# A change to a kernel

A Trainium2 kernel in Tile. Each change is traced through the code before it is run; then its result is given, and at the end why.

## The inputs

From the reference program:

~~~python
D_MODEL = 1024
BATCH = 1
SEQ = 256
DEPTH = 2
CTX_LEN = 256
GRID_W = 64
RMS_EPS = 1e-6
HEAD_DIM = 64
N_Q_HEADS = 8
N_KV_HEADS = 2
Q_PER_KV = N_Q_HEADS // N_KV_HEADS
ATTN_W = N_Q_HEADS * HEAD_DIM
KV_W = N_KV_HEADS * HEAD_DIM
Q_BLOCK = 128
ROPE_THETA = 10000.0
HYENA_W = 256
HYENA_ORDER = 2
HYENA_BANDS = 16
HYENA_POS_DIM = 1 + 2 * HYENA_BANDS
HYENA_HIDDEN = 64
HYENA_INNER = 2
HYENA_FILTER_OUT = HYENA_ORDER * 2 * HYENA_W
HYENA_DECAY_TARGET = 1e-2
HYENA_FAST_PCT = 0.3
HYENA_SLOW_PCT = 1.5
HYENA_MIN_DECAY = -math.log(HYENA_DECAY_TARGET) / HYENA_SLOW_PCT
HYENA_MAX_DECAY = -math.log(HYENA_DECAY_TARGET) / HYENA_FAST_PCT
POOL_W = 256
POOL_WINDOWS = (2, 4, 8, 16)
POOL_GROUP_W = POOL_W // len(POOL_WINDOWS)
GMLP_W = 256
GMLP_CHUNK = 128
GMLP_GROUPS = 4
GMLP_GROUP_W = GMLP_W // GMLP_GROUPS
N_BRANCH = 4
FFN_HIDDEN = ((8 * D_MODEL // 3 + 255) // 256) * 256
Q_OFF = 0
K_OFF = Q_OFF + ATTN_W
V_OFF = K_OFF + KV_W
HY_OFF = V_OFF + KV_W
~~~

The reference program's inputs, by name, type and shape:

~~~text
x: float32 [1, 256, 1024]
c: float32 [1, 1024]
ctx: float32 [1, 256, 1024]
c_ctx: float32 [1024]
w_mod: float32 [2, 1024, 6144]
b_mod: float32 [2, 6144]
norm1_w: float32 [2, 1024]
norm2_w: float32 [2, 1024]
w_in: float32 [2, 1024, 6400]
q_norm_w: float32 [2, 64]
k_norm_w: float32 [2, 64]
hy_conv_w: float32 [2, 3, 768]
hy_conv_b: float32 [2, 768]
hy_w1: float32 [2, 33, 64]
hy_b1: float32 [2, 64]
hy_w2: float32 [2, 2, 64, 64]
hy_b2: float32 [2, 2, 64]
hy_w3: float32 [2, 64, 1024]
hy_freq: float32 [2, 64]
hy_decay: float32 [2, 1024]
hy_skip: float32 [2, 2, 256]
pool_w: float32 [2, 4, 64, 64]
pool_scale: float32 [2, 256]
gm_norm_w: float32 [2, 256]
gm_ws: float32 [2, 4, 128, 128]
gm_bs: float32 [2, 4, 128]
w_br_attn: float32 [2, 512, 1024]
w_br_hyena: float32 [2, 256, 1024]
w_br_pool: float32 [2, 256, 1024]
w_br_gmlp: float32 [2, 256, 1024]
w_out: float32 [2, 1024, 1024]
ffn_w_gate: float32 [2, 1024, 2816]
ffn_w_up: float32 [2, 1024, 2816]
ffn_w_down: float32 [2, 2816, 1024]
final_norm_w: float32 [1024]
~~~

## The kernel

This version passes the check below. Parts that the changes do not touch are left out, as marked.

~~~python
import math
from collections import deque
from contextlib import ExitStack
import numpy as np
import concourse.bass as bass
import concourse.tile as tile
from concourse import mybir
from concourse._compat import with_exitstack
F32 = mybir.dt.float32
F32R = mybir.dt.float32r
BF16 = mybir.dt.bfloat16
AF = mybir.ActivationFunctionType
ALU = mybir.AluOpType
AX = mybir.AxisListType
P = 128
D = 1024
KT = D // P
DEPTH = 2
NCTX = 256
NX = 256
NTOK = NCTX + NX
HEADS = 8
HD = 64
FFN = 2816
NF = FFN // P
NFH = NF // 2
EPS = 1e-6
UNIT = 8 * P
TWO_PI_A = 6.28125
TWO_PI_B = float(np.float32(2 * math.pi - 6.28125))
TWO_PI_C = float(2 * math.pi - 6.28125 - float(np.float32(2 * math.pi - 6.28125)))
MAGIC = 12582912.0
TB = 41
KEEP = ("dft_f", "dft_i")
WB = (5, 4, 4)
LOOK = 2
LOADAT = (4, 6)
BUB = (4, 1)
REST = 1
HRATE = (1.0, 1.0)
QRATE = (1.4, 1.3)
ARATE = (0.7, 1.4)
QN = (3, 4)
LAG = (1, 2)
FIRST = [(0, i) for i in range(8)]
TILES0 = [(0, i) for i in (*range(16, 24), *range(24, 40), *range(44, 48))]
TILES1 = [(1, i) for i in (*range(16), *range(20, 24), *range(24, 40), *range(44, 48))]
MODT = FIRST + TILES0 + TILES1
CHUNKS = ((0, 2), (0, 3), (0, 10), (1, 4), (1, 10))
def f32(ap):
    return ap.bitcast(F32)
def unit_order():
    def mix(units, tiles):
        r, n = [], 0
        for i, u in enumerate(units):
            r.append(u)
            while n * len(units) < (i + 1) * len(tiles):
                r.append(("w_t", MODT.index(tiles[n])))
                n += 1
        return r
    o = []
    for l in range(DEPTH):
        def gates(b, js):
            return [(n, l, j + (10 + b * KT if n == "w_nar" else 0)) for j in js for n in ("w_nar", f"w_br{b}")]
        o += [("w_wide", l, 0, u) for u in range(4)]
        o += [("w_nar", l, i) for i in range(10)]
        mid = gates(3, range(KT)) + [("w_wide", l, 1, u) for u in range(4)]
        mid += gates(2, range(KT)) + gates(1, range(KT)) + gates(0, range(KT))
        if l == 0:
            mid = mix(mid, TILES0)
        o += mid
        o += [("w_out", l, j) for j in range(KT)]
        ff = []
        for half in range(2):
            ff += [("w_ff", l, i, half * NFH + f) for f in range(NFH) for i in range(2)]
            ff += [("w_dn", l, half, u) for u in range(NFH)]
        if l == 0:
            ff = ff[:3] + mix(ff[3:-2], TILES1) + ff[-2:]
        o += ff
    return o
@with_exitstack
def trunk_kernel(ctx: ExitStack, tc: tile.TileContext, I, out: bass.AP):
    nc = tc.nc
    V, S, G, T, SY = nc.vector, nc.scalar, nc.gpsimd, nc.tensor, nc.sync
    cp = ctx.enter_context(tc.tile_pool(name="cp", bufs=1))
    xp = ctx.enter_context(tc.tile_pool(name="xp", bufs=1))
    wp = ctx.enter_context(tc.tile_pool(name="wp", bufs=3))
    tp = ctx.enter_context(tc.tile_pool(name="tp", bufs=TB))
    sp = ctx.enter_context(tc.tile_pool(name="sp", bufs=8))
    pm = ctx.enter_context(tc.tile_pool(name="pm", bufs=4, space=bass.MemoryType.PSUM))
    ps = ctx.enter_context(tc.tile_pool(name="ps", bufs=4, space=bass.MemoryType.PSUM))
    cnt = [0]
    def nm(s):
        cnt[0] += 1
        return f"{s}_{cnt[0]}"
    def t2(dt=F32, s="t"):
        return tp.tile([P, 512], dt, tag="t2", name=nm(s))
    def bank(s="m"):
        return pm.tile([P, 512], F32, tag="m", name=nm("pm" + s))
    def side(s="s"):
        return ps.tile([P, 512], F32, tag="s", name=nm("ps" + s))
    def small(shape, dt=F32, s="sm", bufs=None):
        return sp.tile(shape, dt, tag=s, name=nm(s), bufs=bufs)
    def const(name, shape, dt=F32):
        return cp.tile(shape, dt, tag=name, name=name)
    def load_const(name, shape):
        t = const(name, shape)
        SY.dma_start(out=t, in_=I[name])
        return t
    def split(hi, lo, src):
        S.copy(hi, src)
        V.tensor_sub(lo, src, f32(hi))
    order = unit_order()
    count = {"load": 0, "split": 0, "use": 0, "look": 0}
    raws, ready, later = {}, {}, []
    def load_next():
        i = count["load"]
        if i < len(order):
            count["load"] += 1
            src = I[order[i][0]][order[i][1:]]
            n = src.shape[-1]
            raw = wp.tile([P, UNIT], F32, tag="raw", bufs=WB[0], name=nm("raw"))
            SY.dma_start(out=raw[:, :n], in_=src)
            raws[i] = raw, n
    def split_next(rest=None):
        i = count["split"]
        if i < len(order):
            count["split"] += 1
            raw, n = raws.pop(i)
            if order[i][0] == "w_t":
                mod_tile(raw, order[i][1])
                ready[i] = None
            else:
                hi = wp.tile([P, UNIT], F32R, tag="whi", bufs=WB[1], name=nm("whi"))
                lo = wp.tile([P, UNIT], F32R, tag="wlo", bufs=WB[2], name=nm("wlo"))
                S.copy(hi[:, :n], raw[:, :n])
                def low():
                    V.tensor_sub(lo[:, :n], raw[:, :n], f32(hi[:, :n]))
                if rest is None:
                    low()
                else:
                    rest.append(low)
                ready[i] = hi, lo
            load_next()
    def take():
        i = count["use"]
        while count["split"] <= i:
            split_next()
        count["use"] += 1
        return ready.pop(i)
    def unit(*key):
        while order[count["use"]][0] == "w_t":
            take()
        assert order[count["use"]] == key, (order[count["use"]], key)
        return take()
    def flush():
        fs = later[:]
        later.clear()
        for f in fs:
            f()
    def done():
        while count["split"] < min(count["use"] + count["look"], len(order)):
            split_next()
        flush()
    def mm3(o, wh, wl, xh, xl, first, last):
        T.matmul(o, lhsT=wh, rhs=xh, start=first, stop=False)
        T.matmul(o, lhsT=wh, rhs=xl, start=False, stop=False)
        T.matmul(o, lhsT=wl, rhs=xh, start=False, stop=last)
    pa = load_const("pack_a", [P, 280])
    ccT = pa[:, 0:16].rearrange("p (k c) -> p k c", c=2)
    bmod = pa[:, 16:112].rearrange("p (l c) -> p l c", c=48)
    nw = pa[:, 112:152].rearrange("p (l c) -> p l c", c=KT)
    ident = pa[:, 152:280]
    pb = const("pack_b", [P, 1286])
# ... lines 175 to 184 left out
    V.memset(halfexp, -0.5)
    csf = const("csf", [P, KT, 32])
    V.memset(csf, 0.0)
    S.activation(csf[:, :, 0:2], ccT, AF.Silu)
    cb = const("cb", [P, 2, D])
    junk = const("junk", [P, D], BF16)
    def silu_rows():
        for s in range(2):
            for h in range(2):
                o = bank("cb")
                for k in range(4):
                    kt = 4 * h + k
                    T.matmul(
                        o[:, k * P : k * P + P], lhsT=csf[:, kt, s : s + 1].to_broadcast([P, P]), rhs=ident,
                        start=True, stop=True,
                    )
                (S.copy if h else V.tensor_copy)(cb[:, s, h * 512 : h * 512 + 512], o)
    mod = [const(f"mod{l}", [P, 48, 2]) for l in range(DEPTH)]
    amod = {(l, w): const(f"amod{l}{w}", [P, KT, 2]) for l in range(DEPTH) for w in range(2)}
    mod_bank = {}
    def mod_tile(raw, n):
        l, i = MODT[n]
        for s in range(2):
            V.tensor_tensor_reduce(
                out=junk, in0=raw, in1=cb[:, s, :], scale=1.0, scalar=bmod[:, l, i : i + 1],
                op0=ALU.mult, op1=ALU.add, accum_out=mod[l][:, i, s : s + 1],
            )
        if i in (15, 39):
            w = i // 24
            V.scalar_tensor_tensor(
                amod[l, w], mod[l][:, i - 7 : i + 1, :], 1.0,
                nw[:, 2 * l + w, :].unsqueeze(2).to_broadcast([P, KT, 2]), op0=ALU.add, op1=ALU.mult,
            )
    def mod_tail(l, c):
        o = mod_bank.pop((l, c))
        tr = t2(s="modt")[:32]
        V.transpose(tr, o[:32])
        trv = tr.rearrange("p (j q r) -> p j q r", q=4, r=32)
        for q in range(4):
            rows = slice(32 * q, 32 * q + 32)
            V.tensor_add(
                mod[l][rows, 4 * c : 4 * c + 4, :], trv[:, :, q, 0:2],
                bmod[rows, l, 4 * c : 4 * c + 4].unsqueeze(2).to_broadcast([32, 4, 2]),
            )
    whole = deque()
    def whole_load(l, c):
        for kt in range(KT):
            raw = t2(s="raw")
            k = kt % 2
            SY.dma_start(out=raw, in_=I["w_mod"][CHUNKS.index((l, c)), kt // 2][:, k * 512 : k * 512 + 512])
            whole.append((l, c, kt, raw))
    def whole_mods(n):
        for _ in range(min(n, len(whole))):
            l, c, kt, raw = whole.popleft()
            if kt == 0:
                mod_bank[l, c] = side("mod")
            T.matmul(mod_bank[l, c][:32], lhsT=csf[:, kt, :], rhs=raw, start=(kt == 0), stop=(kt == 7))
            if kt == 7:
                mod_tail(l, c)
    early = {}
    scale_bank = {}
    def early_load(g, u):
        raw = t2(s="raw")
        src = I["w_mod"][CHUNKS.index((0, 2 + g // 2)), u].rearrange("p (k n) -> p k n", k=2)
        h = (g % 2) * 256
        SY.dma_start(out=raw.rearrange("p (k n) -> p k n", k=2), in_=src[:, :, h : h + 256])
        early[g, u] = raw
    def shift_load(i):
        raw = wp.tile([P, UNIT], F32, tag="raw", bufs=WB[0], name=nm("raw"))
        SY.dma_start(out=raw, in_=I["w_t"][i])
        early["shift", i] = raw
    def shift(i):
        mod_tile(early.pop(("shift", i)), i)
    def early_mod(g, us=range(4)):
        if g not in scale_bank:
            scale_bank[g] = side("mod")
        o = scale_bank[g][:32, :256]
        for u in us:
            raw = early.pop((g, u))
            for k in range(2):
                kt = 2 * u + k
                T.matmul(
                    o, lhsT=csf[:, kt, :], rhs=raw[:, k * 256 : k * 256 + 256], start=(kt == 0), stop=(kt == 7)
                )
    def early_tail(g):
        o = scale_bank.pop(g)
        tr = t2(s="modt")[:32]
        V.transpose(tr[:, :256], o[:32, :256])
        trv = tr[:, :256].rearrange("p (j q r) -> p j q r", q=4, r=32)
        js = slice(2 * g, 2 * g + 2)
        m = mod[0][:, 8 + 2 * g : 10 + 2 * g, :]
        for q in range(4):
            rows = slice(32 * q, 32 * q + 32)
            b = bmod[rows, 0, 8 + 2 * g : 10 + 2 * g].unsqueeze(2).to_broadcast([32, 2, 2])
            V.tensor_add(m[rows], trv[:, :, q, 0:2], b)
        V.scalar_tensor_tensor(
            amod[0, 0][:, js, :], m, 1.0, nw[:, 0, js].unsqueeze(2).to_broadcast([P, 2, 2]), op0=ALU.add, op1=ALU.mult
        )
    def sumsq_add(x, acc, j, c0, c1):
        if j == 0:
            S.activation(acc[:, c0:c1], x[j][:, c0:c1], AF.Square)
        else:
            sq = t2(s="sq")
            S.activation(sq[:, c0:c1], x[j][:, c0:c1], AF.Square)
            V.tensor_add(acc[:, c0:c1], acc[:, c0:c1], sq[:, c0:c1])
    def last_sq(x, c0, c1):
        sq = t2(s="sq")
        S.activation(sq[:, c0:c1], x[KT - 1][:, c0:c1], AF.Square)
        return sq
    def rstd(sums, c0, c1):
        nt = (c1 - c0) // P
        o = bank("ss")
        for t in range(nt):
            sl = slice(c0 + t * P, c0 + t * P + P)
            for i, v in enumerate(sums):
                T.matmul(
                    o[:, t : t + 1], lhsT=v[:, sl], rhs=ones[:, 0:1], start=(i == 0), stop=(i == len(sums) - 1)
                )
        r = small([P, 4], F32, "rs")
        V.tensor_scalar(r[:, :nt], o[:, :nt], 1.0 / D, EPS, op0=ALU.mult, op1=ALU.add)
        r2 = small([P, 4], F32, "rs")
        G.tensor_tensor(r2[:, :nt], r[:, :nt], halfexp[:, :nt], op=ALU.pow)
        return r2
    def rstd_bcast(r2, c0, c1):
        nt = (c1 - c0) // P
        dg = t2(s="dg")
        dgv = dg.rearrange("p (t m) -> p t m", m=P)
        V.tensor_tensor(
            dgv[:, :nt],
            ident.unsqueeze(1).to_broadcast([P, nt, P]),
            r2[:, :nt].unsqueeze(2).to_broadcast([P, nt, P]),
            op=ALU.mult,
        )
        rb = side("rb")
        T.matmul(rb[:, c0:c1], lhsT=ones, rhs=dg[:, : c1 - c0], start=True, stop=True)
        return rb
    def norm_tiles(l, which, x, rb, c0, c1, js, between=None):
        a = amod[l, which]
        spans = [(max(c0, 256 * k), min(c1, 256 * k + 256), k) for k in range(2)]
        spans = [v for v in spans if v[0] < v[1]]
        sl = slice(c0, c1)
        prev = None
        for j in list(js) + [None]:
            if j is not None:
                t, h = t2(s="nt"), t2(s="nh")
                hi = xp.tile([P, NTOK], F32R, tag=f"hh{j}", name=nm("hh"))
                lo = xp.tile([P, NTOK], F32R, tag=f"hl{j}", name=nm("hl"))
                V.tensor_mul(t[:, sl], x[j][:, sl], rb[:, sl])
                for a0, a1, k in spans:
                    sh = mod[l][:, 24 * which + j, k : k + 1]
                    S.activation(h[:, a0:a1], t[:, a0:a1], AF.Identity, bias=sh, scale=a[:, j, k : k + 1])
                S.copy(hi[:, sl], h[:, sl])
            if prev is not None:
                ph, phi, plo = prev
                if between is not None:
                    between(0)
                V.tensor_sub(plo[:, sl], ph[:, sl], f32(phi[:, sl]))
                if between is not None:
                    between(1)
                yield phi, plo
            if j is not None:
                prev = (h, hi, lo)
    def sin_of(o, col):
# ... lines 348 to 360 left out
    def mlp_gen():
        o = side("f1")
        T.matmul(o[:, :256], lhsT=hy_w1, rhs=hy_zT, start=True, stop=True)
        h = sin_of(o[:, :256], 0)
        for i in range(2):
            yield
            o = side("f2")
            T.matmul(o[:, :256], lhsT=hy_w2[:, i, :], rhs=h[:, :256], start=True, stop=True)
            h = sin_of(o[:, :256], 1 + i)
        V.tensor_copy(hk, h[:, :256])
        yield
# ... lines 372 to 388 left out
    def spectra_gen(l):
# ... lines 390 to 419 left out
        SY.dma_start(out=skip, in_=I["hy_skip"][l].partition_broadcast(P))
        tot = side("tot")
        for p in range(2):
            T.matmul(tot, lhsT=ones, rhs=abs_[p], start=(p == 0), stop=(p == 1))
# ... lines 424 to 430 left out
        for k in range(2):
            parts = []
            for p in range(2):
                V.tensor_mul(sd[p][k], sd[p][k], rec)
                hi, lo = t2(F32R, "fh"), t2(F32R, "fl")
                split(hi, lo, sd[p][k])
                parts.append((hi, lo))
            if k == 0:
                yield
            for name, col, mat in (
                (("A0", 0, fwd), ("A1", 128, fwd)) if k == 0 else (("B0", 0, nyq), ("B1", 384, fwd), ("C0", 128, nyq))
            ):
                src = parts if name != "C0" else parts0
                o = side("sp")
                for p in range(2):
                    h, lo = mat[p]
                    mm3(o, h[:, col : col + P], lo[:, col : col + P], *src[p], p == 0, p == 1)
                t = t2(s="spec")
                if name in ("A0", "A1", "C0"):
                    V.tensor_add(t, o, skip)
                else:
                    S.copy(t, o)
                spec[name] = t
            parts0 = parts
    def narrow_gen(key, hs, CS):
        hi, lo = unit(*key)
        o = bank("n")
        for k in range(KT):
            if k == KT // 2:
                yield
            hh, hl = hs[k]
            mm3(o[:, CS], hi[:, k * P : k * P + P], lo[:, k * P : k * P + P], hh[:, CS], hl[:, CS], k == 0, k == 7)
        done()
        return o
    def narrow(key, hs, CS):
        g = narrow_gen(key, hs, CS)
        while True:
            try:
                next(g)
            except StopIteration as e:
                return e.value
    def k_major(keys, acts, CS):
        us = [unit(*key) for key in keys]
        os_ = [bank("k") for _ in keys]
        acts = iter(acts)
        got = []
        def mm(n, k):
            hi, lo = us[n]
            mm3(
                os_[n][:, CS], hi[:, k * P : k * P + P], lo[:, k * P : k * P + P],
                got[k][0][:, CS], got[k][1][:, CS], k == 0, k == 7,
            )
        for k in range(KT):
            got.append(next(acts))
            if k:
                whole_mods(REST)
            if k < 6:
                for n in range(len(keys)):
                    mm(n, k)
        for n in range(len(keys)):
            mm(n, 6)
            mm(n, 7)
            count["use"] += n + 1 - len(keys)
            done()
            count["use"] -= n + 1 - len(keys)
        return os_, got
    fill = deque()
    frac = [0.0]
    def pump(n):
        frac[0] += n
        while frac[0] >= 1.0 and fill:
            frac[0] -= 1.0
            try:
                next(fill[0])
            except StopIteration:
                fill.popleft()
        if not fill:
            frac[0] = 0.0
    def drain():
        while fill:
            pump(1)
    def fresh_x(js=range(KT)):
        r = []
        for j in js:
            t = t2(s="x")
            SY.dma_start(out=t, in_=I["xT"][:, j, :])
            r.append(t)
        return r
    def early_loads(g):
        for u in range(4):
            early_load(g, u)
        for i in range(2 * g, 2 * g + 2):
            shift_load(i)
    start = ExitStack()
    start.enter_context(tc.manual_schedule())
    x = fresh_x(range(4))
    for u in range(4):
        early_load(0, u)
    x += fresh_x(range(4, KT))
    for i in range(2):
        shift_load(i)
    load_next()
    early_loads(1)
    silu_rows()
    early_mod(0)
    acc = t2(s="acc")
    for j in range(KT):
        sumsq_add(x, acc, j, 0, NTOK)
    r2 = rstd([acc], 0, NTOK)
    early_tail(0)
    rb = rstd_bcast(r2, 0, NTOK)
    shift(0)
    shift(1)
    load_next()
    rest = []
    split_next(rest)
    for l in range(DEPTH):
        full = l == 0
        C0 = 0 if full else NCTX
        CS = slice(C0, NTOK)
        tts = range(4) if full else range(2, 4)
        halves = [0, 1] if full else [1]
        nh = len(halves)
        hs = []
        def wide_gen(w, tset, ncols):
            os_ = {t: bank("w") for t in tset}
            for u in range(4):
                hi, lo = unit("w_wide", l, w, u)
                for k in range(2):
                    kt = 2 * u + k
                    hh, hl = hs[kt]
                    for t in tset:
                        n = ncols(t)
                        wh, wl = hi[:, k * 512 : k * 512 + n], lo[:, k * 512 : k * 512 + n]
                        sl = slice(t * P, t * P + P)
                        T.matmul(os_[t][:, :n], lhsT=hh[:, sl], rhs=wh, start=(kt == 0), stop=False)
                        T.matmul(os_[t][:, :n], lhsT=hh[:, sl], rhs=wl, start=False, stop=False)
                        T.matmul(os_[t][:, :n], lhsT=hl[:, sl], rhs=wh, start=False, stop=(kt == 7))
                    if k:
                        done()
                    yield os_
        w0 = wide_gen(0, range(4), lambda t: 512 if t in tts else 256)
        if l == 0:
            todo = []
            def between(after):
                if not after:
                    while rest:
                        rest.pop()()
                    return
                for i in todo.pop(0) if todo else ():
                    shift(i)
            for g in range(4):
                if g < 2:
                    early_loads(g + 2)
                    load_next()
                elif g == 2:
                    SY.dma_start(out=pb, in_=I["pack_b"])
                if g:
                    split_next(rest)
                if g < 3:
                    todo = [[2 * g + 2], [2 * g + 3]]
                hs += norm_tiles(l, 0, x, rb, 0, NTOK, range(2 * g, 2 * g + 2), between)
                if g == 3:
                    count["look"] = LOOK
                os_ = next(w0)
                if g < 3:
                    early_mod(g + 1)
                    early_tail(g + 1)
                os_ = next(w0)
            start.close()
        else:
            for h in norm_tiles(l, 0, x, rb, 0, NTOK, range(KT)):
                hs.append(h)
                os_ = next(w0)
                whole_mods(REST)
        sg_ = spectra_gen(0) if l == 0 else iter(())
        kk = t2(s="kk").rearrange("p (t d) -> p t d", t=4)
        vst = small([P, 4, 2, P], F32R, "vst", 1)
        gv = [t2(s="gv") for _ in range(2)]
        for t in range(4):
            S.copy(kk[:, t, :], os_[t][:, 0:128])
            src = os_[t][:, 128:256].rearrange("p (g d) -> p g d", d=64)
            S.copy(vst[:, t, :, 0:64], src)
            if t in tts:
                S.copy(gv[t // 2][:, (t % 2) * 256 : (t % 2) * 256 + 256], os_[t][:, 256:])
            V.tensor_sub(vst[:, t, :, 64:128], src, f32(vst[:, t, :, 0:64]))
        gv = {t: gv[t // 2][:, (t % 2) * 256 : (t % 2) * 256 + 256] for t in tts}
        vec = sp.tile([P, 1434], F32, tag="vec", name=nm("vec"), bufs=1)
        SY.dma_start(out=vec, in_=I["vec"][l])
        cw = vec[:, 0:24].rearrange("p (a b) -> p a b", b=4)
        qkw = vec[:, 24:152].rearrange("p (a b) -> p a b", b=64)
# ... lines 622 to 627 left out
        for w in range(2):
            for i, (half, cs_) in enumerate(((0, 0), (1, 1), (0, 1), (1, 0))):
                G.tensor_mul(
                    rt[:, w, i],
                    rope[:, cs_],
                    qkw[:, w, 32 * half : 32 * half + 32].unsqueeze(1).to_broadcast([P, 2, 32]),
                )
        def qk_sums(src, nh_, bias):
            n = nh_ * 64
            sq = t2(s="sq")
            S.activation(sq[:, :n], src, AF.Square)
            ss = small([P, 8], F32, "ss")
            V.reduce_sum(ss[:, :nh_], sq[:, :n].rearrange("p (h d) -> p h d", d=64), axis=AX.X)
            V.tensor_scalar(ss[:, :nh_], ss[:, :nh_], bias[0], bias[1], op0=ALU.mult, op1=ALU.add)
            r = small([P, 8], F32, "ss")
            G.tensor_tensor(r[:, :nh_], ss[:, :nh_], halfexp[:, :nh_], op=ALU.pow)
            return r
        def qk_turn(src, r, nh_, w, t):
            n = nh_ * 64
            o = t2(s="qn")
            o3 = o[:, :n].rearrange("p (h d) -> p h d", d=64)
            V.tensor_mul(
                o3, src.rearrange("p (h d) -> p h d", d=64), r[:, :nh_].unsqueeze(2).to_broadcast([P, nh_, 64])
            )
            if t < 2:
                V.tensor_mul(o3, o3, qkw[:, w, :].unsqueeze(1).to_broadcast([P, nh_, 64]))
                return o
            z_ = t2(s="qr")
# ... lines 656 to 658 left out
            def tab(i):
                return rt[:, w, i, t - 2, :].unsqueeze(1).to_broadcast([P, nh_, 32])
            e, od = o3[:, :, 0:32], o3[:, :, 32:64]
            V.tensor_mul(z3[:, :, 0:32], e, tab(0))
# ... lines 663 to 762 left out
        def pool_out(i):
            o = side("pl")
            T.matmul(o[:, CS], lhsT=plw[:, i, :], rhs=pooled[i][:, CS], start=True, stop=True)
            y = t2(s="py")
            S.activation(y[:, CS], o[:, CS], AF.Copy, scale=pls[:, i : i + 1])
            hi, lo = t2(F32R, "plh"), t2(F32R, "pll")
            split(hi[:, CS], lo[:, CS], y[:, CS])
            br[6 + i] = (hi, lo)
# ... lines 771 to 816 left out
        merged = []
        def gates_gen(b, js, final=False):
            k0, k1 = ktb[b]
            nk = k1 - k0
            for j in js:
# ... lines 822 to 834 left out
                if first:
                    m[j] = t2(s="mg")
                def add(j=j, th=th, o=o, first=first):
                    dst = m[j] if first else th
                    V.scalar_tensor_tensor(dst[:, CS], th[:, CS], 1.0, o[:, CS], op0=ALU.add, op1=ALU.mult)
                    if not first:
                        V.tensor_add(m[j][:, CS], m[j][:, CS], th[:, CS])
                    if final:
                        h_, l_ = t2(F32R, "mgh"), t2(F32R, "mgl")
                        S.activation(h_[:, CS], m[j][:, CS], AF.Copy, scale=0.5)
                        V.scalar_tensor_tensor(
                            l_[:, CS], m[j][:, CS], 0.5, f32(h_[:, CS]), op0=ALU.mult, op1=ALU.subtract
                        )
                        merged.append((h_, l_))
                later.append(add)
                yield
        def pool_outs():
            pool_out(0)
            pool_out(1)
            yield
        def chain(*gens):
            for g in gens:
                yield from g
        for _ in chain(hyena_in_gen(), gm_gen(0), gm_gen(1), pool_gen(0), pool_gen(1)):
            next(sg_, None)
        for _ in sg_:
            pass
        def weave(a, b):
            for i, _ in enumerate(b):
                if i % 3 == 2:
                    next(a, None)
                yield
            yield from a
        fill.extend([weave(k_gen(), gates_gen(3, range(KT))), pool_outs()])
        spec = spectra[l]
        def hyena_gen():
            fwd = split_const("dft_f", 2)
            inv = split_const("dft_i", 2)
            def token_major(tiles, tt):
                o = side("tm")
                for s in halves:
                    for c in range(2):
                        T.transpose(
                            o[:, s * 256 + c * P : s * 256 + c * P + P],
                            tiles[c][:, s * 256 + tt * P : s * 256 + tt * P + P],
                            ident,
                        )
                return o
# ... lines 883 to 896 left out
            def seqs(t):
                return t.rearrange("p (s c) -> p s c", c=256)[:, halves[0] :, :]
            for od in range(2):
                def kb(name):
                    return spec[name][:, od * 256 : od * 256 + 256].unsqueeze(1).to_broadcast([P, nh, 256])
# ... lines 902 to 964 left out
        for _ in hyena_gen():
# ... lines 966 to 975 left out
        for _ in range(len(tts) + QN[l]):
# ... lines 977 to 992 left out
        def att_scale(e, den, nk):
            rd = small([P, 1], F32, "rd")
            V.reciprocal(rd, den)
            S.activation(e[:, :nk], e[:, :nk], AF.Copy, scale=rd)
# ... lines 997 to 1013 left out
        def att_values(hp, seq, b):
# ... lines 1015 to 1032 left out
            S.copy(bot[0:64, :], av[64:128, :])
            if hp not in ao:
                ao[hp] = t2(s="ao")
            for b_ in range(2):
# ... lines 1037 to 1047 left out
        es = {}
        for i in range(len(blocks) + LAG[l] + 2):
            if i < len(blocks):
                while 2 * blocks[i][0] not in qst:
                    next(qg)
                es[i] = att_scores(*blocks[i])
# ... lines 1054 to 1056 left out
            k = i - LAG[l]
            if 0 <= k < len(blocks):
                att_transpose(*blocks[k], es.pop(k)[0])
            if i < len(blocks):
                att_scale(*es[i])
            pump(rate)
            k -= 1
            if 0 <= k < len(blocks) and blocks[k][3] == 1:
                att_values(*blocks[k][:3])
        drain()
        for _ in gates_gen(0, range(KT), True):
            pass
        flush()
        def residual(o, j, gi):
            for k in halves:
                sl = slice(k * 256, k * 256 + 256)
                V.scalar_tensor_tensor(
                    x[j][:, sl], o[:, sl], mod[l][:, gi * 8 + j, k : k + 1], x[j][:, sl], op0=ALU.mult, op1=ALU.add
                )
        if l == 0:
            x = fresh_x()
        acc = t2(s="acc")
        os_, _ = k_major([("w_out", l, j) for j in range(3)], merged, CS)
        for j in range(KT):
            if j < 3:
                o = os_[j]
            else:
                o = narrow(("w_out", l, j), merged, CS)
            residual(o, j, 2)
            if j < KT - 1:
                sumsq_add(x, acc, j, C0, NTOK)
            if j == LOADAT[0]:
                whole_load(l, 10)
        last = last_sq(x, C0, NTOK)
        r2 = rstd([acc, last], C0, NTOK)
        whole_mods(BUB[0])
        rb = rstd_bcast(r2, C0, NTOK)
        whole_mods(BUB[1])
        pre, hs = k_major(
            [("w_ff", l, i % 2, i // 2) for i in range(3)], norm_tiles(l, 1, x, rb, C0, NTOK, range(KT)), CS
        )
        acc = t2(s="acc")
        xw, fin = {}, {}
        def final_weigh(j):
            xw[j] = t2(s="xw")
            S.activation(xw[j][:, CS], x[j][:, CS], AF.Copy, scale=nw[:, 2 * DEPTH, j : j + 1])
        def final_turn(j):
            for t in range(NX // P):
                if j % 4 == 0:
                    fin[t, j // 4] = side("fin")
                c = (j % 4) * P
                T.transpose(fin[t, j // 4][:, c : c + P], xw[j][:, C0 + t * P : C0 + t * P + P], ident)
        for half in range(2):
            hid = []
            for f in range(NFH):
                o12 = []
                sg = t2(s="sg")
                for i in range(2):
                    if pre:
                        o = pre.pop(0)
                    else:
                        o = narrow(("w_ff", l, i, half * NFH + f), hs, CS)
                    if i == 0:
# ... lines 1120 to 1122 left out
                S.copy(h_[:, CS], sg[:, CS])
                later.append(lambda l_=l_, sg=sg, h_=h_: V.tensor_sub(l_[:, CS], sg[:, CS], f32(h_[:, CS])))
                hid.append((h_, l_))
            flush()
            sg_ = spectra_gen(1) if l == 0 and half == 1 else iter(())
            for j in range(KT):
                o = bank("d")
# ... lines 1130 to 1138 left out
                    if n % 8 == 7:
                        done()
                residual(o, j, 5)
                if half == 1 and j < KT - 1:
                    sumsq_add(x, acc, j, C0, NTOK)
                if not full and half == 1:
                    if j:
                        final_turn(j - 1)
                    if j < KT - 1:
                        final_weigh(j)
                next(sg_, None)
                if full and half == 1 and j == LOADAT[1]:
                    whole_load(1, 4)
            for _ in sg_:
                pass
        last = last_sq(x, C0, NTOK)
        r2 = rstd([acc, last], C0, NTOK)
        if full:
            whole_mods(BUB[0])
            rb = rstd_bcast(r2, C0, NTOK)
            whole_mods(BUB[1])
    final_weigh(KT - 1)
    final_turn(KT - 1)
    for t in range(NX // P):
        for h in range(2):
            y = t2(s="fin")
            if h:
                S.activation(y, fin[t, h], AF.Copy, scale=r2[:, t : t + 1])
            else:
                V.tensor_scalar(y, fin[t, h], r2[:, t : t + 1], None, op0=ALU.mult)
            SY.dma_start(out=out[t * P : t * P + P, h * 512 : h * 512 + 512], in_=y)
def _constants():
    n = 256
# ... lines 1172 to 1175 left out
    z = np.concatenate([t[:, None], np.cos(ang), np.sin(ang)], axis=-1).astype(np.float32)
    c = {"hy_zT": z.T, "hy_negt": (-t).reshape(2, P).T}
    r, col = np.meshgrid(np.arange(4, dtype=np.float32), np.arange(64, dtype=np.float32), indexing="ij")
    inv = (np.float32(10000.0) ** (-np.arange(0, 32, 2, dtype=np.float32) / np.float32(32))).astype(np.float32)
    a = np.concatenate([r.reshape(-1, 1) * inv, col.reshape(-1, 1) * inv], axis=-1).astype(np.float32)
    cs = np.stack([np.cos(a), np.sin(a)]).astype(np.float32)
    c["rope"] = np.ascontiguousarray(cs.reshape(2, 2, P, 32).transpose(2, 0, 1, 3))
    p = np.arange(n)
    ic = np.empty((P, 2, n), np.float32)
# ... lines 1185 to 1197 left out
    fw = np.concatenate([co, si_n], axis=1)
    c["dft_f"] = np.ascontiguousarray(fw.reshape(2, P, 512).transpose(1, 0, 2)).astype(np.float32)
    co_n = co[:, :P].copy()
    co_n[:, 0] = alt
    ny = np.concatenate([si[:, :P], co_n], axis=1)
    c["dft_n"] = np.ascontiguousarray(ny.reshape(2, P, 256).transpose(1, 0, 2).reshape(P, 1, 512)).astype(np.float32)
    iv = np.concatenate([co.T, si_n.T], axis=0) * (2.0 / 512)
    iv[0] *= 0.5
    iv[256] *= 0.5
    c["dft_i"] = np.ascontiguousarray(iv.reshape(2, 2, P, n).transpose(2, 0, 1, 3).reshape(P, 2, 512)).astype(np.float32)
    return c
def _layout(i):
    L = DEPTH
    def a(n):
        return np.asarray(i[n])
    def feat(v):
        return v.reshape(v.shape[:-1] + (-1, P)).swapaxes(-1, -2)
    def cols(w):
        k, n = w.shape[1:]
        return w.reshape(L, k // P, P, n // P, P).transpose(0, 3, 2, 1, 4)
    def blocks(w):
        k, n = w.shape[1:]
        t = w.reshape(L, k // P, P, n // P, P).transpose(0, 3, 1, 2, 4).reshape(L, -1, 8, P, P)
        return t.transpose(0, 1, 3, 2, 4).reshape(L, -1, P, 1024)
    o = {}
    xs = np.concatenate([a("ctx")[0], a("x")[0]], axis=0)
    o["xT"] = xs.T.reshape(KT, P, NTOK).transpose(1, 0, 2)
    o["ccT"] = np.stack([a("c_ctx"), a("c")[0]], axis=-1).reshape(KT, P, 2).transpose(1, 0, 2)
    o["bmod"] = feat(a("b_mod")).transpose(1, 0, 2)
    o["nw"] = np.stack(
        [feat(v) for l in range(L) for v in (a("norm1_w")[l], a("norm2_w")[l])] + [feat(a("final_norm_w"))], axis=1
    )
    w = a("w_mod").reshape(L, 4, 2, P, 12, 512).transpose(0, 4, 1, 3, 2, 5).reshape(L, 12, 4, P, 1024)
    o["w_mod"] = np.stack([w[v] for v in CHUNKS])
    w = a("w_mod").reshape(L, D, 48, P).transpose(0, 2, 3, 1)
    o["w_t"] = np.stack([w[v] for v in MODT])
    w = a("w_in")
    eo = np.concatenate([np.arange(0, 64, 2), np.arange(1, 64, 2)])
    qc = (np.arange(8)[:, None] * 64 + eo).ravel()
    kc = 512 + (np.arange(2)[:, None] * 64 + eo).ravel()
    wide = np.concatenate([kc, np.arange(640, 768), np.arange(2048, 2304), qc])
    ww = w[:, :, wide].reshape(L, 4, 2, P, 2, 512).transpose(0, 4, 1, 3, 2, 5)
    o["w_wide"] = ww.reshape(L, 2, 4, P, 1024)
    nar = np.concatenate([np.arange(768, 1536), np.arange(1792, 2048), np.arange(1536, 1792), np.arange(2304, 6400)])
    o["w_nar"] = cols(w[:, :, nar]).reshape(L, 42, P, 1024)
    for b, n in enumerate(("w_br_attn", "w_br_hyena", "w_br_pool", "w_br_gmlp")):
        k = a(n).shape[1]
        o[f"w_br{b}"] = cols(a(n)).reshape(L, 8, P, k)
    o["w_out"] = cols(a("w_out")).reshape(L, 8, P, 1024)
    o["w_ff"] = np.stack([cols(a("ffn_w_gate")), cols(a("ffn_w_up"))], axis=1).reshape(L, 2, NF, P, 1024)
    o["w_dn"] = np.stack([blocks(a("ffn_w_down")[:, NFH * P * h : NFH * P * (h + 1)]) for h in range(2)], axis=1)
    qkw = np.concatenate([a("q_norm_w")[:, eo], a("k_norm_w")[:, eo]], axis=1)
    cv = np.concatenate([a("hy_conv_w"), a("hy_conv_b")[:, None]], axis=1)
    hy_conv = cv.reshape(L, 4, 6, P).transpose(0, 3, 2, 1)
    o["hy_w1"] = np.concatenate([a("hy_w1")[0], a("hy_w1")[1]], axis=1)
    w2 = np.zeros((P, 2, P), np.float32)
    for l in range(L):
        w2[64 * l : 64 * l + 64, :, 64 * l : 64 * l + 64] = a("hy_w2")[l].transpose(1, 0, 2)
    o["hy_w2"] = w2
    o["hy_b"] = np.stack(
        [a("hy_b1").ravel(), a("hy_b2")[:, 0].ravel(), a("hy_b2")[:, 1].ravel(), a("hy_freq").ravel()], axis=1
    )
# ... lines 1260 to 1263 left out
    o["hy_decay"] = a("hy_decay")
    o["hy_skip"] = a("hy_skip").reshape(L, 512)
    plw = np.zeros((L, P, 2, P), np.float32)
    for g in range(4):
        q = slice(64 * (g % 2), 64 * (g % 2) + 64)
        plw[:, q, g // 2, q] = a("pool_w")[:, g]
    def rows(v):
        return np.broadcast_to(v[:, None], (L, P) + v.shape[1:])
    gmb = np.repeat(a("gm_bs").reshape(L, 2, 2, P).transpose(0, 2, 1, 3), 64, axis=1)
    parts = [
        hy_conv, rows(qkw), rows(a("gm_norm_w")), gmb, a("gm_ws").transpose(0, 3, 1, 2), plw, feat(a("pool_scale"))
    ]
    o["vec"] = np.concatenate([v.reshape(L, P, -1) for v in parts], axis=2)
    return o
def _pack(o):
    def side(names):
        r = []
        for n in names:
            v = o.pop(n)
            v = v.reshape(v.shape[0], -1)
            r.append(np.concatenate([v, np.zeros((P - v.shape[0], v.shape[1]), np.float32)]))
        return np.concatenate(r, axis=1)
    o["pack_a"] = side(["ccT", "bmod", "nw", "ident"])
    o["pack_b"] = side(["hy_zT", "hy_w1", "hy_w2", "hy_b", "hy_negt", "rope", "invc"])
    return o
def kernel(**inputs):
# ... lines 1290 to 1294 left out
    aps = {
        k: nc.dram_tensor(f"in_{k}", v.shape, F32, kind="ExternalInput").ap() for k, v in arrays.items()
    }
    out = nc.dram_tensor("out", (NX, D), F32, kind="ExternalOutput").ap()
# ... lines 1299 to 1303 left out
~~~

## The check

Each version is built for the chip and then run in the instruction-level simulator with its race detector on. The run must end, and the outputs must be finite and agree with the reference within bounds. A version can fail by a data race, a semaphore race, a deadlock, NaN or inf, wrong values, a read of memory that it has not written, or a refusal by the build. The simulator fills memory that was never written with NaN and refuses most reads of bytes that still belong to an earlier tile. Tile gives a tile its slot at its first write; tiles of one tag take their slots in the order in which the code first writes them, while other ready work may be reordered; a deadlock over slots is found when the kernel is built.

## Change 1, to the kernel above

~~~diff
--- before.py
+++ after.py
@@ -42,11 +42,11 @@
 ARATE = (0.7, 1.4)
 QN = (3, 4)
 LAG = (1, 2)
-FIRST = [(0, i) for i in range(8)]
 TILES0 = [(0, i) for i in (*range(16, 24), *range(24, 40), *range(44, 48))]
 TILES1 = [(1, i) for i in (*range(16), *range(20, 24), *range(24, 40), *range(44, 48))]
-MODT = FIRST + TILES0 + TILES1
-CHUNKS = ((0, 2), (0, 3), (0, 10), (1, 4), (1, 10))
+MODT = TILES0 + TILES1
+CHUNKS = [(0, (8 + i, 9 + i, i, i + 1)) for i in range(0, 8, 2)]
+CHUNKS += [(l, tuple(range(4 * c, 4 * c + 4))) for l, c in ((0, 10), (1, 4), (1, 10))]
 def f32(ap):
     return ap.bitcast(F32)
 def unit_order():
@@ -201,85 +201,59 @@
                 (S.copy if h else V.tensor_copy)(cb[:, s, h * 512 : h * 512 + 512], o)
     mod = [const(f"mod{l}", [P, 48, 2]) for l in range(DEPTH)]
     amod = {(l, w): const(f"amod{l}{w}", [P, KT, 2]) for l in range(DEPTH) for w in range(2)}
-    mod_bank = {}
     def mod_tile(raw, n):
         l, i = MODT[n]
         for s in range(2):
-            V.tensor_tensor_reduce(
+            r = V.tensor_tensor_reduce(
                 out=junk, in0=raw, in1=cb[:, s, :], scale=1.0, scalar=bmod[:, l, i : i + 1],
                 op0=ALU.mult, op1=ALU.add, accum_out=mod[l][:, i, s : s + 1],
             )
+            tc.keep_in_program_order(r)
         if i in (15, 39):
             w = i // 24
             V.scalar_tensor_tensor(
                 amod[l, w], mod[l][:, i - 7 : i + 1, :], 1.0,
                 nw[:, 2 * l + w, :].unsqueeze(2).to_broadcast([P, KT, 2]), op0=ALU.add, op1=ALU.mult,
             )
-    def mod_tail(l, c):
-        o = mod_bank.pop((l, c))
-        tr = t2(s="modt")[:32]
-        V.transpose(tr, o[:32])
-        trv = tr.rearrange("p (j q r) -> p j q r", q=4, r=32)
-        for q in range(4):
-            rows = slice(32 * q, 32 * q + 32)
-            V.tensor_add(
-                mod[l][rows, 4 * c : 4 * c + 4, :], trv[:, :, q, 0:2],
-                bmod[rows, l, 4 * c : 4 * c + 4].unsqueeze(2).to_broadcast([32, 4, 2]),
-            )
-    whole = deque()
-    def whole_load(l, c):
+    mod_bank = {}
+    chunks = deque()
+    def chunk_load(c):
         for kt in range(KT):
             raw = t2(s="raw")
             k = kt % 2
-            SY.dma_start(out=raw, in_=I["w_mod"][CHUNKS.index((l, c)), kt // 2][:, k * 512 : k * 512 + 512])
-            whole.append((l, c, kt, raw))
-    def whole_mods(n):
-        for _ in range(min(n, len(whole))):
-            l, c, kt, raw = whole.popleft()
+            SY.dma_start(out=raw, in_=I["w_mod"][c, kt // 2][:, k * 512 : k * 512 + 512])
+            chunks.append((c, kt, raw))
+    def chunk_mods(n):
+        for _ in range(min(n, len(chunks))):
+            c, kt, raw = chunks.popleft()
             if kt == 0:
-                mod_bank[l, c] = side("mod")
-            T.matmul(mod_bank[l, c][:32], lhsT=csf[:, kt, :], rhs=raw, start=(kt == 0), stop=(kt == 7))
-            if kt == 7:
-                mod_tail(l, c)
-    early = {}
-    scale_bank = {}
-    def early_load(g, u):
-        raw = t2(s="raw")
-        src = I["w_mod"][CHUNKS.index((0, 2 + g // 2)), u].rearrange("p (k n) -> p k n", k=2)
-        h = (g % 2) * 256
-        SY.dma_start(out=raw.rearrange("p (k n) -> p k n", k=2), in_=src[:, :, h : h + 256])
-        early[g, u] = raw
-    def shift_load(i):
-        raw = wp.tile([P, UNIT], F32, tag="raw", bufs=WB[0], name=nm("raw"))
-        SY.dma_start(out=raw, in_=I["w_t"][i])
-        early["shift", i] = raw
-    def shift(i):
-        mod_tile(early.pop(("shift", i)), i)
-    def early_mod(g, us=range(4)):
-        if g not in scale_bank:
-            scale_bank[g] = side("mod")
-        o = scale_bank[g][:32, :256]
-        for u in us:
-            raw = early.pop((g, u))
-            for k in range(2):
-                kt = 2 * u + k
+                mod_bank[c] = side("mod")
+            o = mod_bank[c]
+            for q in range(4):
                 T.matmul(
-                    o, lhsT=csf[:, kt, :], rhs=raw[:, k * 256 : k * 256 + 256], start=(kt == 0), stop=(kt == 7)
+                    o[32 * q : 32 * q + 32, :P], lhsT=csf[:, kt, :], rhs=raw[:, q * P : q * P + P],
+                    start=(kt == 0), stop=(kt == KT - 1),
                 )
-    def early_tail(g):
-        o = scale_bank.pop(g)
-        tr = t2(s="modt")[:32]
-        V.transpose(tr[:, :256], o[:32, :256])
-        trv = tr[:, :256].rearrange("p (j q r) -> p j q r", q=4, r=32)
-        js = slice(2 * g, 2 * g + 2)
-        m = mod[0][:, 8 + 2 * g : 10 + 2 * g, :]
-        for q in range(4):
-            rows = slice(32 * q, 32 * q + 32)
-            b = bmod[rows, 0, 8 + 2 * g : 10 + 2 * g].unsqueeze(2).to_broadcast([32, 2, 2])
-            V.tensor_add(m[rows], trv[:, :, q, 0:2], b)
-        V.scalar_tensor_tensor(
-            amod[0, 0][:, js, :], m, 1.0, nw[:, 0, js].unsqueeze(2).to_broadcast([P, 2, 2]), op0=ALU.add, op1=ALU.mult
-        )
+            if kt == KT - 1:
+                chunk_tail(c)
+    def chunk_tail(c):
+        l, tiles = CHUNKS[c]
+        o = mod_bank.pop(c)
+        tr = t2(s="modt")
+        V.transpose(tr[:, :P], o[:, :P])
+        trv = tr[:, :P].rearrange("p (b r) -> p b r", r=32)[:, :, 0:2]
+        nb = 2 if c < 4 else 4
+        for b in range(0, 4, nb):
+            js = slice(tiles[b], tiles[b] + nb)
+            V.tensor_add(
+                mod[l][:, js, :], trv[:, b : b + nb, :], bmod[:, l, js].unsqueeze(2).to_broadcast([P, nb, 2])
+            )
+        if c < 4:
+            js = slice(2 * c, 2 * c + 2)
+            V.scalar_tensor_tensor(
+                amod[0, 0][:, js, :], mod[0][:, 8 + 2 * c : 10 + 2 * c, :], 1.0,
+                nw[:, 0, js].unsqueeze(2).to_broadcast([P, 2, 2]), op0=ALU.add, op1=ALU.mult,
+            )
     def sumsq_add(x, acc, j, c0, c1):
         if j == 0:
             S.activation(acc[:, c0:c1], x[j][:, c0:c1], AF.Square)
@@ -483,7 +457,7 @@
         for k in range(KT):
             got.append(next(acts))
             if k:
-                whole_mods(REST)
+                chunk_mods(REST)
             if k < 6:
                 for n in range(len(keys)):
                     mm(n, k)
@@ -516,32 +490,20 @@
             SY.dma_start(out=t, in_=I["xT"][:, j, :])
             r.append(t)
         return r
-    def early_loads(g):
-        for u in range(4):
-            early_load(g, u)
-        for i in range(2 * g, 2 * g + 2):
-            shift_load(i)
     start = ExitStack()
     start.enter_context(tc.manual_schedule())
-    x = fresh_x(range(4))
-    for u in range(4):
-        early_load(0, u)
-    x += fresh_x(range(4, KT))
-    for i in range(2):
-        shift_load(i)
+    x = fresh_x()
+    chunk_load(0)
     load_next()
-    early_loads(1)
+    chunk_load(1)
+    load_next()
     silu_rows()
-    early_mod(0)
     acc = t2(s="acc")
     for j in range(KT):
         sumsq_add(x, acc, j, 0, NTOK)
     r2 = rstd([acc], 0, NTOK)
-    early_tail(0)
     rb = rstd_bcast(r2, 0, NTOK)
-    shift(0)
-    shift(1)
-    load_next()
+    chunk_mods(KT)
     rest = []
     split_next(rest)
     for l in range(DEPTH):
@@ -571,38 +533,29 @@
                     yield os_
         w0 = wide_gen(0, range(4), lambda t: 512 if t in tts else 256)
         if l == 0:
-            todo = []
             def between(after):
                 if not after:
                     while rest:
                         rest.pop()()
-                    return
-                for i in todo.pop(0) if todo else ():
-                    shift(i)
             for g in range(4):
                 if g < 2:
-                    early_loads(g + 2)
-                    load_next()
+                    chunk_load(g + 2)
                 elif g == 2:
                     SY.dma_start(out=pb, in_=I["pack_b"])
                 if g:
                     split_next(rest)
-                if g < 3:
-                    todo = [[2 * g + 2], [2 * g + 3]]
                 hs += norm_tiles(l, 0, x, rb, 0, NTOK, range(2 * g, 2 * g + 2), between)
                 if g == 3:
                     count["look"] = LOOK
                 os_ = next(w0)
-                if g < 3:
-                    early_mod(g + 1)
-                    early_tail(g + 1)
+                chunk_mods(KT)
                 os_ = next(w0)
             start.close()
         else:
             for h in norm_tiles(l, 0, x, rb, 0, NTOK, range(KT)):
                 hs.append(h)
                 os_ = next(w0)
-                whole_mods(REST)
+                chunk_mods(REST)
         sg_ = spectra_gen(0) if l == 0 else iter(())
         kk = t2(s="kk").rearrange("p (t d) -> p t d", t=4)
         vst = small([P, 4, 2, P], F32R, "vst", 1)
@@ -1086,12 +1039,12 @@
             if j < KT - 1:
                 sumsq_add(x, acc, j, C0, NTOK)
             if j == LOADAT[0]:
-                whole_load(l, 10)
+                chunk_load(4 if full else 6)
         last = last_sq(x, C0, NTOK)
         r2 = rstd([acc, last], C0, NTOK)
-        whole_mods(BUB[0])
+        chunk_mods(BUB[0])
         rb = rstd_bcast(r2, C0, NTOK)
-        whole_mods(BUB[1])
+        chunk_mods(BUB[1])
         pre, hs = k_major(
             [("w_ff", l, i % 2, i // 2) for i in range(3)], norm_tiles(l, 1, x, rb, C0, NTOK, range(KT)), CS
         )
@@ -1148,15 +1101,15 @@
                         final_weigh(j)
                 next(sg_, None)
                 if full and half == 1 and j == LOADAT[1]:
-                    whole_load(1, 4)
+                    chunk_load(5)
             for _ in sg_:
                 pass
         last = last_sq(x, C0, NTOK)
         r2 = rstd([acc, last], C0, NTOK)
         if full:
-            whole_mods(BUB[0])
+            chunk_mods(BUB[0])
             rb = rstd_bcast(r2, C0, NTOK)
-            whole_mods(BUB[1])
+            chunk_mods(BUB[1])
     final_weigh(KT - 1)
     final_turn(KT - 1)
     for t in range(NX // P):
@@ -1227,8 +1180,8 @@
     o["nw"] = np.stack(
         [feat(v) for l in range(L) for v in (a("norm1_w")[l], a("norm2_w")[l])] + [feat(a("final_norm_w"))], axis=1
     )
-    w = a("w_mod").reshape(L, 4, 2, P, 12, 512).transpose(0, 4, 1, 3, 2, 5).reshape(L, 12, 4, P, 1024)
-    o["w_mod"] = np.stack([w[v] for v in CHUNKS])
+    w = a("w_mod").reshape(L, 4, 2, P, 48, 4, 32).transpose(0, 1, 3, 2, 5, 4, 6)
+    o["w_mod"] = np.stack([w[l][..., list(tiles), :].reshape(4, P, 1024) for l, tiles in CHUNKS])
     w = a("w_mod").reshape(L, D, 48, P).transpose(0, 2, 3, 1)
     o["w_t"] = np.stack([w[v] for v in MODT])
     w = a("w_in")
~~~

### Trace

1. The diff, hunk by hunk.
- Constants: `FIRST` goes. `MODT = TILES0 + TILES1`. `CHUNKS` becomes seven entries `(l, tiles)`.
- `mod_tile`: each reduce is passed to `tc.keep_in_program_order(r)`.
- `mod_tail`, `whole_*`, `early_*`, `shift*` go. `chunk_load` (tag t2, eight tiles), `chunk_mods` (one bank of tag s, four matmuls per kt) and `chunk_tail` (one t2 tile, `mod`, `amod`) arrive.
- `k_major`: renamed call.
- Start: x, chunk 0, a raw unit, chunk 1, a raw unit, then compute.
- The g loop: `chunk_load(g + 2)` for g < 2, `chunk_mods(KT)` between the two `next(w0)`.
- Later loads become chunks 4, 5 and 6.
- `_layout`: `w_mod` is repacked.

2. Constants. The first four entries are (8,9,0,1), (10,11,2,3), (12,13,4,5), (14,15,6,7) for layer 0. Then come (0,40..43), (1,16..19) and (1,40..43). Are all 48 tiles of each layer produced? For layer 0 the chunks give 0..15 and 40..43, and `TILES0` gives 16..39 and 44..47: 48. For layer 1 `TILES1` gives 0..15, 20..39 and 44..47, and the chunks give 16..19 and 40..43: 48. `MODT.index` and `o["w_t"]` use the same shortened list, so the indices agree.

3. The host layout. `reshape(L, 4, 2, P, 48, 4, 32)` names u, k, p, tile, q, r. The transpose (0,1,3,2,5,4,6) gives L, u, p, k, q, tile, r. `w[l][..., list(tiles), :]` is [4, P, 2, 4, 4, 32], and 2·4·4·32 = 1024. Column k·512 + q·128 + b·32 + r therefore holds feature 32q + r of tile `tiles[b]`. `chunk_load` reads `I["w_mod"][c, kt // 2][:, k * 512 : k * 512 + 512]` with k = kt % 2, so row kt·128 + p meets `csf[:, kt, :]`. The contraction matches.

4. The matmul. For q = 0 the output is partitions 0..31, for q = 3 it is 96..127, each [32, 128], from `lhsT` [128, 32] and `rhs` [128, 128]. The operands are fp32 and the output is 512 bytes per partition, inside one bank. Are start partitions 32, 64 and 96 legal? The Trainium skill's TensorE page puts column tiles at output partitions 0/32/64/96 and asks that the output start there; each q does. Whether the builder adds a limit for fp32 at 96 is not visible, so a residue of risk remains.

5. Do the four interleaved groups clear one another? At kt = 0, q = 0 starts quadrant 0, then q = 1 starts quadrant 1, and so on. The Trainium skill's PSUM page measures the zero region as the bank times the written quadrants, and calls groups in different quadrants independent. Each output covers exactly one quadrant. At kt = 1 all four add and at kt = 7 they stop. All use row tile 0 with K = 128, so the hazard between different row tiles does not arise.

6. The tail. `V.transpose(tr[:, :P], o[:, :P])` reads 128 partitions by 128 columns. Is every byte written? `csf` is memset to zero over 32 columns, then columns 0:2 are filled, so rows 32q..32q+31 are all written by M = 32. Sixteen blocks are turned in place: tr[32q+r, 32b+s] = o[32q+s, 32b+r]. `trv` takes s = 0:2 and gives [P, 4, 2], with partition 32q+r the feature within the tile, as `mod` wants. One input is PSUM and the output is SBUF, legal for VectorE.

7. The adds. For c = 0, nb = 2: b = 0 writes mod tiles 8:10 and b = 2 writes 0:2. For c = 3: 14:16 and 6:8. For c = 4, nb = 4: one pass over 40:44. Operands are [P, nb, 2] throughout. `amod[0, 0][:, js, :]` takes 2c:2c+2 from mod 8+2c:10+2c after it is written; Tile tracks that dependency. For c = 3 this is columns 6:8 of 8.

8. Who writes before each norm read? `norm_tiles` at g = 0 reads shift tiles 0,1 and amod 0,1; `chunk_mods(KT)` before the loop consumes chunk 0. At g = 0 the eight entries popped are chunk 1, for g = 1. At g = 1 chunk 2, loaded at g = 0, is popped. At g = 2 chunk 3, loaded at g = 1, is popped. At g = 3 the deque is empty and `min(8, 0)` gives no trip. Each chunk is complete before its group.

9. Raw units. Two `load_next` calls, then `split_next` pops unit 0 and loads unit 2. The lead is two units afterwards. Can `raws.pop(i)` miss? The load count stays i + 2 when i is split, so no. Tag raw has five slots; two or three are held. The passing code led by four, so this only loads later. Wide unit g is split at the start of g for g ≥ 1, and its `low` runs in `between(0)`, called once the second tile of the group is open, before `next(w0)`.

10. Slots of t2 under the manual order. At start, 8 x + 16 raw + acc + at most 7 squares = 32, plus dg and modt, 34. When chunk 2 is loaded, live are 8 x and 8 of chunk 1; chunk 0, acc, squares and dg have had their last readers issued earlier. Does a load wait on something behind it in the queue? Its waits are on PE, ScalarE and VectorE work fed by x, chunk 0 and the raw units, all issued earlier. At g = 1 live are 8 x, 8 of chunk 2, 8 of chunk 3 and four norm tiles: 28 of 41. No cycle forms.

11. PSUM of tag s. `rb` holds one bank and `mod_bank` one more, of four. Inside the start block nothing else takes side banks. The `w0` banks are tag m, four of four; `silu_rows` and `rstd` banks of tag m are evacuated before them.

12. Later chunks. Chunk 4 loads at j = 4; 4 + 1 + 7 slots in the bubbles and `k_major` cover its eight steps before `residual(o, j, 5)` reads tiles 40..47. Chunk 5 gets 4 + 1, then the rest in layer 1's norm loop, before the gate 2 read of tiles 16..19. Chunk 6 follows chunk 4's path. Each load finds an empty deque, so banks do not mix.

13. `keep_in_program_order(r)` takes the reduce returned by the call. `mod_tile` no longer runs in the manual block. An order equal to the written order adds no backward edge, since `raw` and `cb` are written earlier in the code. The definition of this call is not printed, so only its name supports that reading. Left-out lines such as spectra_gen and att_values are untouched.

14. Weighing. No fault has appeared. The riskiest new access is the matmul into `o[96:128, :P]`, with its accumulation interleaved with three others; the per-quadrant zero region and the permitted starts close it. What is left is a possible build refusal of that operand or of the new call. The forecast is a pass.

Verdict before the run: it passes the check (chance of passing: 77 in 100).

### Result

The version passed the check. It also gave the right result on a Trainium2 chip.

## Why change 1 passed

A near version read memory that it had not written, or went out of bounds:

~~~text
RuntimeError: Attempt to read data for psum tensor psmod_1080_4600 (id: 212) accessed memory that's potentially conflicting with
  - pssc_902_3668 (line 101, id: 181)
~~~

From that version to this one (the hunks that bear on the fault; 10 others are left out):

~~~diff
--- before.py
+++ after.py
@@ -216,70 +216,43 @@
                 nw[:, 2 * l + w, :].unsqueeze(2).to_broadcast([P, KT, 2]), op0=ALU.add, op1=ALU.mult,
             )
-    def mod_tail(l, c):
-        o = mod_bank.pop((l, c))
-        tr = t2(s="modt")[:32]
-        V.transpose(tr, o[:32])
-        trv = tr.rearrange("p (j q r) -> p j q r", q=4, r=32)
-        for q in range(4):
-            rows = slice(32 * q, 32 * q + 32)
-            V.tensor_add(
-                mod[l][rows, 4 * c : 4 * c + 4, :], trv[:, :, q, 0:2],
-                bmod[rows, l, 4 * c : 4 * c + 4].unsqueeze(2).to_broadcast([32, 4, 2]),
-            )
-    whole = deque()
-    def whole_load(l, c):
+    mod_bank = {}
+    chunks = deque()
+    def chunk_load(c):
         for kt in range(KT):
             raw = t2(s="raw")
             k = kt % 2
-            SY.dma_start(out=raw, in_=I["w_mod"][CHUNKS.index((l, c)), kt // 2][:, k * 512 : k * 512 + 512])
-            whole.append((l, c, kt, raw))
-    def whole_mods(n):
-        for _ in range(min(n, len(whole))):
-            l, c, kt, raw = whole.popleft()
+            SY.dma_start(out=raw, in_=I["w_mod"][c, kt // 2][:, k * 512 : k * 512 + 512])
+            chunks.append((c, kt, raw))
+    def chunk_mods(n):
+        for _ in range(min(n, len(chunks))):
+            c, kt, raw = chunks.popleft()
             if kt == 0:
-                mod_bank[l, c] = side("mod")
-            for g in range(4):
-                T.matmul(mod_bank[l, c][32 * g : 32 * g + 32, :128], lhsT=csf[:, kt, :], rhs=raw[:, g * 128 : g * 128 + 128], start=(kt == 0), stop=(kt == 7))
-            if kt == 7:
-                mod_tail(l, c)
-    early = {}
-    scale_bank = {}
-    def early_load(g, u):
-        raw = t2(s="raw")
-        src = I["w_mod"][CHUNKS.index((0, 2 + g // 2)), u].rearrange("p (k n) -> p k n", k=2)
-        h = (g % 2) * 256
-        SY.dma_start(out=raw.rearrange("p (k n) -> p k n", k=2), in_=src[:, :, h : h + 256])
-        early[g, u] = raw
-    def shift_load(i):
-        raw = wp.tile([P, UNIT], F32, tag="raw", bufs=WB[0], name=nm("raw"))
-        SY.dma_start(out=raw, in_=I["w_t"][i])
-        early["shift", i] = raw
-    def shift(i):
-        mod_tile(early.pop(("shift", i)), i)
-    def early_mod(g, us=range(4)):
-        if g not in scale_bank:
-            scale_bank[g] = side("mod")
-        o = scale_bank[g][:32, :256]
-        for u in us:
-            raw = early.pop((g, u))
-            for k in range(2):
-                kt = 2 * u + k
+                mod_bank[c] = side("mod")
+            o = mod_bank[c]
+            for q in range(4):
                 T.matmul(
-                    o, lhsT=csf[:, kt, :], rhs=raw[:, k * 256 : k * 256 + 256], start=(kt == 0), stop=(kt == 7)
+                    o[32 * q : 32 * q + 32, :P], lhsT=csf[:, kt, :], rhs=raw[:, q * P : q * P + P],
+                    start=(kt == 0), stop=(kt == KT - 1),
                 )
-    def early_tail(g):
-        o = scale_bank.pop(g)
-        tr = t2(s="modt")[:32]
-        V.transpose(tr[:, :256], o[:32, :256])
-        trv = tr[:, :256].rearrange("p (j q r) -> p j q r", q=4, r=32)
-        js = slice(2 * g, 2 * g + 2)
-        m = mod[0][:, 8 + 2 * g : 10 + 2 * g, :]
-        for q in range(4):
-            rows = slice(32 * q, 32 * q + 32)
-            b = bmod[rows, 0, 8 + 2 * g : 10 + 2 * g].unsqueeze(2).to_broadcast([32, 2, 2])
-            V.tensor_add(m[rows], trv[:, :, q, 0:2], b)
-        V.scalar_tensor_tensor(
-            amod[0, 0][:, js, :], m, 1.0, nw[:, 0, js].unsqueeze(2).to_broadcast([P, 2, 2]), op0=ALU.add, op1=ALU.mult
-        )
+            if kt == KT - 1:
+                chunk_tail(c)
+    def chunk_tail(c):
+        l, tiles = CHUNKS[c]
+        o = mod_bank.pop(c)
+        tr = t2(s="modt")
+        V.transpose(tr[:, :P], o[:, :P])
+        trv = tr[:, :P].rearrange("p (b r) -> p b r", r=32)[:, :, 0:2]
+        nb = 2 if c < 4 else 4
+        for b in range(0, 4, nb):
+            js = slice(tiles[b], tiles[b] + nb)
+            V.tensor_add(
+                mod[l][:, js, :], trv[:, b : b + nb, :], bmod[:, l, js].unsqueeze(2).to_broadcast([P, nb, 2])
+            )
+        if c < 4:
+            js = slice(2 * c, 2 * c + 2)
+            V.scalar_tensor_tensor(
+                amod[0, 0][:, js, :], mod[0][:, 8 + 2 * c : 10 + 2 * c, :], 1.0,
+                nw[:, 0, js].unsqueeze(2).to_broadcast([P, 2, 2]), op0=ALU.add, op1=ALU.mult,
+            )
     def sumsq_add(x, acc, j, c0, c1):
         if j == 0:
~~~

The rule comes from the message and the stated check: the simulator refuses most reads of bytes that this tile has not written and that still belong to an earlier tile. The easiest place to break it is the read of the bank in `chunk_tail`. The four matmuls per `kt` write `o[32 * q : 32 * q + 32, :P]`, so 128 partitions by 128 columns, and `V.transpose(tr[:, :P], o[:, :P])` reads exactly that. `csf` is 32 columns wide and zero beyond its first two, so all 32 rows of each quadrant are written.

The near version had the same four matmuls in `whole_mods`, into `mod_bank[l, c][32 * g : 32 * g + 32, :128]`, but kept `V.transpose(tr, o[:32])`. That reads 32 partitions by 512 columns. On those partitions only columns 0 to 127 were written; the other 384, or 1536 bytes per partition, were left from an earlier tile. The message names that pair: `psmod_1080_4600` read over `pssc_902_3668`. The `early_mod` path cannot be the source, since `early_mod` writes `[:32, :256]` and `early_tail` reads the same 256 columns.

Two more things must match. The Trainium skill's PSUM page measures the zero region as bank times written quadrants, so the four interleaved groups keep their sums. The `_layout` repack puts feature 32q + r of each tile in quadrant q, where `trv` reads it.

The trace in hindsight. The forecast was right. Step 6 decided it: it asked whether every byte of `o[:, :P]` is written and counted the rows and columns. Step 5 closed the interleaved accumulation by quadrant, and step 3 the repack. Recounted: 8 + 16 + 1 + 7 = 32 and 34 with dg and modt; 8 + 8 + 8 + 4 = 28; 4 + 1 + 7 = 12 steps for chunk 4's eight. The result settles two open doubts: the fp32 output at partition 96 (step 4) builds and gives right values on the chip, and `keep_in_program_order` (step 13, a guess from the name) is accepted. Step 14 ranked the matmul output as riskiest; the near run points to the transpose's read.

To carry over. When matmul outputs are moved from one wide strip of a PSUM bank to several partition quadrants, compare the rows and columns written with those that the following read covers, and check that the host layout and the scatter after it use the same split.
